# A change to a kernel

A Trainium2 kernel in raw Bass. Each change is traced through the code before it is run; then its result is given, and at the end why.

## The inputs

From the reference program:

~~~python
D_MODEL = 1024
BATCH = 1
SEQ = 512
DEPTH = 1
N_MIXERS = 2
N_ATTN_LAYERS = (DEPTH + N_MIXERS - 1) // N_MIXERS
N_FOURIER_LAYERS = DEPTH // N_MIXERS
N_DIFF_HEADS = 8
DIFF_HEAD_DIM = D_MODEL // N_DIFF_HEADS // 2
DIFF_V_DIM = 2 * DIFF_HEAD_DIM
Q_BLOCK = 128
N_FOURIER_GROUPS = 4
FOURIER_GROUP_DIM = D_MODEL // N_FOURIER_GROUPS
N_EXPERT_GROUPS = 4
EXPERTS_PER_GROUP = 4
N_EXPERTS = N_EXPERT_GROUPS * EXPERTS_PER_GROUP
EXPERT_TOP_K = 2
D_EXPERT = D_MODEL // 2
N_ADA = 6
ADA_INIT_SCALE = 0.5
EPS = 1e-6
DEPTH_2 = 2
N_ATTN_HEADS = 8
HEAD_DIM = D_MODEL // 16
ATTN_DIM = N_ATTN_HEADS * HEAD_DIM
FORGET_BIAS_MEAN = 3.0
POOL_WINDOWS = (2, 4, 8, 16)
N_POOL_GROUPS = len(POOL_WINDOWS)
POOL_GROUP_DIM = D_MODEL // 8
POOL_DIM = N_POOL_GROUPS * POOL_GROUP_DIM
EVEN_IN_DIM = 3 * ATTN_DIM + N_ATTN_HEADS + POOL_DIM
EVEN_MIX_DIM = ATTN_DIM + POOL_DIM
CONV_DIM = D_MODEL
CONV_WIDTH = 31
D_FF = 2816
FFN_CONV_WIDTH = 3
N_EVEN = (DEPTH_2 + 1) // 2
def setup_inputs(seed=0):
    out = dict(first_inputs(seed))
    for name, value in second_inputs(seed + 1).items():
        if name != "x":
            out[name + "_2"] = value
    return out
def setup_inputs(seed=0):
    import zlib
    import numpy as np
    out = dict(_drawn_inputs(seed))
    spreads = {}
    factors = {'norm_mix': 5.969,
     'norm_ffn': 4.306,
     'attn_lam_q1': 200.0,
     'attn_lam_k1': 53.16,
     'attn_lam_q2': 8.0,
     'attn_lam_k2': 8.0,
     'attn_subln': 6.316,
     'router_group_b': 8.0,
     'router_expert_b': 8.0,
     'even_q_norm_g_2': 6.118,
     'even_k_norm_g_2': 4.964,
     'odd_dw_b_2': 3.254,
     'odd_ln_b_2': 6.627,
     'ffn_conv_b_2': 3.172}
    for name, (base, spread) in spreads.items():
        noise = np.random.default_rng([zlib.crc32(name.encode()), seed]).standard_normal(out[name].shape)
        drawn = base * np.exp(spread * noise) if base else spread * noise
        out[name] = __import__('jax').numpy.asarray(drawn.astype(out[name].dtype))
    for name, factor in factors.items():
        out[name] = (out[name] * factor).astype(out[name].dtype)
    return out
~~~

## The kernel

This version passes the check below. Parts that the changes do not touch are left out, as marked.

~~~python
from contextlib import ExitStack
import concourse.bass as bass
from concourse import mybir
F32 = mybir.dt.float32
F32R = mybir.dt.float32r
I32 = mybir.dt.int32
U32 = mybir.dt.uint32
ALU = mybir.AluOpType
ACT = mybir.ActivationFunctionType
AX = mybir.AxisListType
P = 128
T = 512
NT = T // P
D = 1024
KC = D // P
H = 8
DH = 64
NE = 16
NG = 4
# ... lines 20 to 22 left out
FC = FF // P
WIN = (2, 4, 8, 16)
TAPS = 31
SLOTS = 4
AHEAD = 2
RING = 12
# ... lines 29 to 32 left out
MEAN = 6
SUMMED = KC - 2
LATE = 2
COPIES = 2 * NE - LATE
# ... lines 37 to 42 left out
A_GROUPS = 32 // SLOTS
STREAM_B = 180
POOL_TAPS = 9
SHIFTS = 4
GROUPS = P // 32
PE_SETS = 3
# ... lines 49 to 54 stand in the diff
ON_FRESH = (3, 5, 7, 9)
CONV_I = 24
LAM_INIT = 0.2
Q2, K2, U2, OUT2 = 4, 5, 6, 16
GSTEPS = NT * H
SPREAD_AFTER = {15: 4, 16: 5, 18: 6, 19: 7}
# ... lines 61 to 73 left out
CONST = Cols([("eps", 1), ("eps2", 1), ("one", 1), ("pick", NT * P), ("ident", P), ("upto", P), ("before", P), ("dist", 2 * T - P), ("causal", P),
# ... lines 75 to 81 left out
class Stream:
    def __init__(self, sem, name, src, raw, hi, lo, loaded=None, before=0):
        self.src, self.raw, self.hi, self.lo = src, raw, hi, lo
        self.loaded = [sem(f"{name}_loaded{s}") for s in range(SLOTS)] if loaded is None else loaded
        self.before = before
        self.hi_done = sem(f"{name}_hi_done")
        self.lo_done = sem(f"{name}_lo_done")
        self.used = sem(f"{name}_used")
    def load(self, sp, i, c, src_i=None):
        s = c % SLOTS
        j = i if src_i is None else src_i
        src = self.src[j:j + 1, s] if isinstance(j, int) else self.src[bass.ds(j, 1), s]
        sp.wait_ge(self.lo_done, i * SLOTS + (c + 1))
        sp.dma_start(self.raw[:, s, :], src).then_inc(self.loaded[s], 16)
    def split_hi(self, act, i, c):
        s = c % SLOTS
        act.wait_ge(self.loaded[s], i * 16 + (self.before + 16 * (c // SLOTS + 1)))
        act.wait_ge(self.used, i * SLOTS + (c + 1))
        act.activation(self.hi[:, s, :], self.raw[:, s, :], ACT.Copy).then_inc(self.hi_done, 1)
    def split_lo(self, dve, i, c):
        s = c % SLOTS
        dve.wait_ge(self.hi_done, i * SLOTS + (c + 1))
        dve.tensor_tensor(self.lo[:, s, :], self.raw[:, s, :], self.hi[:, s, :].bitcast(F32),
                          ALU.subtract).then_inc(self.lo_done, 1)
    def ready(self, pe, i, c):
# ... lines 107 to 112 left out
class ExpertStream:
    def __init__(self, sem, src, ring, hi, lo, loaded):
        self.src, self.ring, self.hi, self.lo = src, ring, hi, lo
        self.loaded = loaded
        self.hi_done = sem("m_hi_done")
        self.lo_done = sem("m_lo_done")
        self.used = sem("m_used")
    def load(self, sp, base, i, c):
        sp.wait_ge(self.lo_done, base + (c + 1))
        src = self.src[i:i + 1, c] if isinstance(i, int) else self.src[bass.ds(i, 1), c]
        sp.dma_start(self.ring[:, c], src).then_inc(self.loaded[c][0], 16)
    def split_hi(self, act, base, lap, c):
        loaded, before = self.loaded[c % RING]
        act.wait_ge(loaded, lap * 16 + (before + 16 * (c // RING + 1)))
        act.wait_ge(self.used, base + (c + 1))
        act.activation(self.hi[c % PARTS_M], self.ring[:, c % RING], ACT.Copy).then_inc(self.hi_done, 1)
    def split_lo(self, dve, base, c):
        dve.wait_ge(self.hi_done, base + (c + 1))
        dve.tensor_tensor(self.lo[c % PARTS_M], self.ring[:, c % RING], self.hi[c % PARTS_M].bitcast(F32),
                          ALU.subtract).then_inc(self.lo_done, 1)
    def ready(self, pe, base, c):
# ... lines 134 to 138 left out
def build(nc, a, out):
    ctx = ExitStack()
    with ctx:
        def sb(name, shape, dt=F32, stack=ctx):
            return stack.enter_context(nc.sbuf_tensor(name, shape, dt))
        def sem(name):
# ... lines 145 to 155 left out
        with ExitStack() as st:
            tmp = sb("tmp", [P, 4, T], stack=st)
# ... lines 158 to 172 left out
        std, rstd = junk[:, 0], junk[:, 1]
# ... lines 174 to 205 left out
        with ExitStack() as st:
# ... lines 207 to 220 left out
            r_kept = const[:, CONST["before"].start:CONST["before"].start + T]
            sel = const[:, CONST["before"].start:CONST["dist"].stop].rearrange("p (h c) -> p h c", h=H)
# ... lines 223 to 229 left out
        with ExitStack() as st:
            with ExitStack() as st2:
                act_out = sb("act_out", [P, KC, T], stack=st2)
            blocks = act_out[:].rearrange("p k (n c) -> p (k n) c", c=32)
            c_lo = sb("c_lo", [P, KC, T], F32R, stack=st)
            c_hi = sb("c_hi", [P, KC, T], F32R, stack=st)
            conv = sb("conv", [P, KC, T], stack=st)
# ... lines 237 to 242 stand in the diff
        with ExitStack() as st:
            with ExitStack() as st2:
                sb("h_tok_at", [P, KC * T], stack=st2)
                h_tok = sb("h_tok", [P, NT, D], stack=st2)
            y_tok = sb("y_tok", [P, 2, NT, D], stack=st)
            e_x0 = sb("e_x0", [P, D], stack=st)
# ... lines 249 to 256 left out
            e_y0 = sb("e_y0", [P, D], stack=st)
            m_hi = sb("m_hi", [P, PARTS_M - SLOTS, 1024], F32R, stack=st)
            m_lo = sb("m_lo", [P, PARTS_M - SLOTS, 1024], F32R, stack=st)
            e_x = [e_x0, sb("e_x1", [P, D], stack=st)]
            e_y = [e_y0, sb("e_y1", [P, D], stack=st)]
# ... lines 262 to 277 left out
            std_of = tmp[:, 0].rearrange("p (t c) -> p t c", t=NT)
# ... lines 279 to 285 left out
        h_dram = nc.dram_tensor("h_dram", (T, D), F32, kind="Internal").ap()
        s_dram = nc.dram_tensor("s_dram", (1, D), F32, kind="Internal").ap()
        y_dram = nc.dram_tensor("y_dram", (2 * T + LATE, D), F32, kind="Internal").ap()
        c_dram = nc.dram_tensor("c_dram", (H, T), F32, kind="Internal").ap()
        ps = ctx.enter_context(nc.psum_tensor("ps", [P, 8, T], F32))
        SSQ, RB = 7, 6
        def o_bank(h):
            return SSQ if h < 5 or h == H - 1 else h - 5
        def s_bank(g):
            return 0 if g >= CARRY else g % 2 * 2
        def p_bank(m):
# ... lines 297 to 302 stand in the diff
            return g // 8, g % 2, g % 8 // 2
        def turned_at(t):
            return (0, 2, 4, 0)[t]
        R_AT = 2 * P
        LAM_AT = T - 2
        STEPS = NT * H
# ... lines 309 to 312 left out
        def C(name, i=0, w=None):
            s = CONST[name]
            return const[:, s] if w is None else const[:, s.start + i:s.start + i + w]
        def PR(name, i=0, w=None):
            s = PARAM[name]
            return param[:, s] if w is None else param[:, s.start + i:s.start + i + w]
# ... lines 319 to 322 left out
        sa = Stream(sem, "a", a["w_a"], raw, w_hi, w_lo)
        def sems(names):
            return [sem(n) for n in names.split()]
        in_const, in_x, in_x1, in_param, in_c = sems("in_const in_x in_x1 in_param in_c")
        in_ada = [sem(f"in_ada{f}") for f in range(KC)]
        in_late = [sem(f"in_late{s}") for s in range(SLOTS)]
        sb_ = Stream(sem, "b", a["w_b"], raw, w_hi, w_lo, in_late, 16 * KC)
        fetched = [sem(f"fetched{s}") for s in range(2)]
        sm = ExpertStream(sem, a["w_m"], ring, [w_hi[:, s] for s in range(SLOTS)] + [m_hi[:, s] for s in range(PARTS_M - SLOTS)],
# ... lines 332 to 336 left out
        late_done = sem("late_done")
        x_new, sq_done, sq_free = sems("x_new sq_done sq_free")
        std_done, rstd_done, rms_step, rb_done = sems("std_done rstd_done rms_step rb_done")
        t_done, hhi_done, hlo_done = sems("t_done hhi_done hlo_done")
# ... lines 341 to 357 left out
        out_sem = sem("out_sem")
# ... lines 359 to 361 left out
        wf_done = sem("wf_done")
        f_step, f_exp = sems("f_step f_exp")
        negc_done, glu_zero = ones_done, rb_copied
        sel_done = sem("sel_done")
        c_stored, c_spread = in_c, y_loaded
        win_step, mix_step, mixed_done, pool_mm = sems("win_step mix_step mixed_done pool_mm")
        g_ck, g_nck, g_s, g_free, g_nm, g_exp, g_r, g_p = sems(
            "g_ck g_nck g_s g_free g_nm g_exp g_r g_p")
        g_tr, g_pt, g_o, g_hi, g_lo = sems("g_tr g_pt g_o g_hi g_lo")
        tap0, tap1, conv_done, silu2, gv_done, ghi_done, glo_done, down_done = sems(
            "tap0 tap1 conv_done silu2 gv_done ghi_done glo_done down_done")
# ... lines 373 to 378 stand in the diff
        def shifted_rows(p, g, first, sets):
            n = SHIFTS * (sets - 1) + T
            rows = glu[32 * g:32 * (g + 1), p, first:first + n]
            return shifted[:, p, g, 0:n], bass.AP(rows.tensor, rows.offset, [rows.ap[0], [1, SHIFTS], rows.ap[1]])
        block = ctx.enter_context(nc.Block())
        @block.sync
        def _(sp):
# ... lines 386 to 419 left out
            sp.dma_start(shift_read[:], s_dram.broadcast_to([P, D])).then_inc(shift_in, 16)
# ... lines 421 to 469 left out
            def shift_rows_of(q, p, first, sets, groups=GROUPS):
                sp.wait_ge(glu_done, q + 3)
                for g in range(groups):
                    sp.dma_start(*shifted_rows(p, g, first, sets)).then_inc(shifted_in[p], 16)
# ... lines 474 to 493 left out
        def _(act):
            norm = [0]
            def rms_square(n, j, k, ready=None, src=x, sem=x_new):
                if j == 0:
                    sqrt_table()
                if ready is not None:
                    act.wait_ge(sem, ready + j + 1)
                act.wait_ge(sq_free, KC * n + j + 1)
                act.activation(tmp[:, j % 4], src[:, k], ACT.Square).then_inc(sq_done, 1)
            def squares_of_both(ready):
                for j, k in enumerate(LAST_FIRST):
                    act.wait_ge(x_new, ready + j + 1)
                    act.wait_ge(sq_free, KC * 2 + max(4, 2 * j - 2))
                    act.activation(tmp[:, j % 4], x[:, k], ACT.Square).then_inc(sq_done, 1)
            def sqrt_table():
                act.activation(scrap[:, 0:1], ones[:, 0:1], ACT.Sqrt)
            def rms_squares(n, ready=None, src=x, order=range(KC), sem=x_new):
                for j, k in enumerate(order):
                    rms_square(n, j, k, ready, src, sem)
            def gained_hi(k, f, ready):
                act.wait_ge(x_new, ready + k + 1)
                act.activation(h_hi[:, k], x[:, k], ACT.Copy, scale=PR("ffn_norm", f * KC + k, 1)).then_inc(hhi_done, 1)
# ... lines 516 to 525 left out
            def rms_std(n):
                act.wait_ge(sq_free, 4 + KC * (n + 1))
                act.activation(std, ps[:, sum_bank(n), 0:P], ACT.Sqrt, bias=C("eps"), scale=1.0 / D).then_inc(std_done, 1)
# ... lines 529 to 579 left out
            def exps(g, half):
                act.wait_ge(nm_ready, g + 1)
                act.activation(at_p[:, g % 2 * 2 + half], at_p[:, g % 2 * 2 + half], ACT.Exp,
                               bias=at_nm[:, g % 2, half:half + 1],
# ... lines 584 to 734 left out
            def square_qk(i, key):
                bank = 5 if key else 3 if i else SSQ
# ... lines 737 to 739 left out
                act.activation(sq2[:, key], ps[:, bank], ACT.Square).then_inc(b_sq, 1)
            def ln_qk(i, key):
                act.wait_ge(b_ms, 2 * i + key + 1)
                bank = SSQ if i else 2 + key
                act.activation(sq2[:, key], ps[:, bank], ACT.Ln, bias=C("eps")).then_inc(b_ln, 1)
# ... lines 745 to 747 left out
            def evict_u(i):
                sb_.multiplied(act, 0, U2 + 3 * i)
                act.activation(u2[:, i, 16:], ps[:, 1], ACT.Copy).then_inc(u2_done, 1)
            def pooled_hi(g):
                act.wait_ge(pool_mm, g + 1)
                act.activation(a_hi[:, NG + g], ps[:, SSQ], ACT.Copy, scale=PR("pool_scale", g, 1)).then_inc(hhi_done, 1)
            def first_neg_c():
                act.wait_ge(g_ck, 1)
                act.activation(nck[:, 0], ps[:, 0], ACT.Copy).then_inc(g_nck, 1)
            def g_exps(g):
                n = (head_step(g)[2] + 1) * P
                act.wait_ge(g_nm, g + 1)
                act.activation(tmp[:, g % 4, 0:n], tmp[:, g % 4, 0:n], ACT.Exp, bias=at_nm[:, g % 2, 0:1],
                               accum_out=at_sum[:, g % 2, 0:1]).then_inc(g_exp, 1)
            def g_turned(g):
                n = head_step(g)[2] + 1
                act.wait_ge(g_tr, g + 1)
                if g >= 2:
                    act.wait_ge(g_o, g // 2)
                act.activation(pt2[:, g % 2, 0:n].rearrange("p k c -> p (k c)"), ps[:, 4, 0:n * P], ACT.Copy)\
                   .then_inc(g_pt, 1)
            def g_out_hi(both):
                i, q = both // NT, both % NT
                act.wait_ge(g_o, both + 1)
                act.activation(a_hi[:, i, q * P:(q + 1) * P], ps[:, RB, 0:P], ACT.Copy).then_inc(g_hi, 1)
# ... lines 773 to 824 left out
            def ffn_act(f, n, t_at, i0, c0):
                rms_std(n)
                sb_.split_hi(act, i0, c0 + AHEAD)
                def up(it, first):
                    for c in range(SLOTS):
# ... lines 830 to 834 left out
                        act.activation(tmp[:, c], ps[:, c], ACT.Identity,
                                       scale=PR_at("ffn_w", it, 6, 3 * p + (f * 2 + val) * 3 * FC + 2),
                                       bias=PR_at("ffn_b", it, 2, p + (f * 2 + val) * FC)).then_inc(tap0, 1)
                        if val:
                            act.wait_ge(conv_done, it * 4 + (f * 2 * FC + 4 + c))
                            act.activation(tmp[:, c - 1], tmp[:, c - 1], ACT.Silu).then_inc(silu2, 1)
                            act.wait_ge(gv_done, it * 2 + (f * FC + p + 1))
                            at = slice(p, p + 1) if first else bass.ds(it * 2 + p, 1)
                            act.activation(gv_hi[:, at], tmp[:, c:c + 1], ACT.Copy).then_inc(ghi_done, 1)
# ... lines 844 to 858 left out
            def conv_act(it, first, last=False):
                for c in range(SLOTS):
                    if first and c == 1:
                        sb_.split_hi(act, 22, 2 + c + AHEAD)
                    if c % 2:
# ... lines 864 to 866 left out
                        act.activation(sig[:, p], ps[:, c], ACT.Sigmoid).then_inc(sig_done, 1)
# ... lines 868 to 873 left out
                        act.activation(part[:, p], glu[:, p, 0:T], ACT.Identity, bias=PR_at("dw_b", it, 2, p),
                                       scale=PR_at("dw_w", it, 2 * TAPS, p * TAPS)).then_inc(prod_done, 1)
                        for j in range(1, POOL_TAPS):
                            if j in SPLIT_AT:
                                sb_.split_hi(act, it + 22, 2 + c + 3 + SPLIT_AT.index(j))
                            n = p * (POOL_TAPS - 1) + j - 1
                            act.wait_ge(part_step, it * (2 * POOL_TAPS - 2) + (n + 1))
                            act.activation(prod[:, n % 4], glu[:, p, j:j + T], ACT.Copy,
                                           scale=PR_at("dw_w", it, 2 * TAPS, p * TAPS + j)).then_inc(prod_done, 1)
            conv_act(0, True)
# ... lines 884 to 891 stand in the diff
                act.activation(act_out[:, k], tmp[:, k % 4], ACT.Silu, bias=PR("ln_b", k, 1)).then_inc(ln_silu, 1)
                act.wait_ge(ln_silu, k + 1)
                act.activation(c_hi[:, k], act_out[:, k], ACT.Copy).then_inc(hhi_done, 1)
            split_and_square(sb_, 26, 2, KC, 8, 5 * KC, 1, gain=1)
            ffn_act(1, 8, 6 * KC, 28, 2)
        @block.tensor
        def _(pe):
            def rms_sum(n, k, src=None):
                pe.wait_ge(sq_done, KC * n + k + 1)
                sum_of(tmp[:, k % 4] if src is None else src[:, k], 0, k == 0, k == KC - 1, bank=sum_bank(n))
            def sum_of(sq, at, first, end, by=None, bank=SSQ, free=True):
                for t in range(NT):
                    last = pe.matmul(ps[32 * t:32 * (t + 1), bank, at:at + P], ones[:, 0:32] if by is None else by, sq[:, t * P:(t + 1) * P],
                                     start=first, stop=end, skip_group_check=True, tile_position=(0, 32 * t))
                if free:
                    last.then_inc(sq_free, 1)
            def rms_three(n, j):
                if j == SUMMED - 1:
                    pe.wait_ge(sq_free, 4 + KC * n + SUMMED)
                    sum_of(squares_of(n), 0, True, False, bank=sum_bank(n), free=False)
# ... lines 912 to 932 stand in the diff
            def parts_made(k, at):
                pe.wait_ge(hlo_done, at + k + 1)
            def product(dst, w, k, first, last, src_hi=None, src_lo=None):
                hi, lo = w
                a_hi = h_hi[:, k] if src_hi is None else src_hi
                a_lo = h_lo[:, k] if src_lo is None else src_lo
                pe.matmul(dst, hi, a_hi, start=first, stop=False, skip_group_check=True)
                pe.matmul(dst, hi, a_lo, start=False, stop=False, skip_group_check=True)
                return pe.matmul(dst, lo, a_hi, start=False, stop=last, skip_group_check=True)
            def two_products(i, c, banks, at=None, stream=sb_, between=None, src=None):
                stream.ready(pe, i, c + 1)
                for k in range(KC):
# ... lines 945 to 948 left out
                    for n in range(2):
                        last = product(ps[:, banks + n], stream.parts(c + n, k), k, k == 0, k == KC - 1,
                                       *(() if src is None else (src[0][:, k], src[1][:, k])))
# ... lines 952 to 959 left out
            pe.sem_inc(sa.used, SLOTS)
            pe.sem_inc(sq_free, 4)
# ... lines 962 to 964 left out
            pe.wait_ge(rstd_done, 1)
# ... lines 966 to 1013 left out
            def turn_o(h):
                if h == 0:
                    pe.wait_ge(acc_free, 2 * H)
                elif h < 5 or h == H - 1:
                    pe.wait_ge(hlo_done, KC + min(h, 5))
# ... lines 1019 to 1298 left out
            def mean_square(i, key):
# ... lines 1300 to 1306 left out
                bank = SSQ if i else 2 + key
# ... lines 1308 to 1314 left out
            def running_sum():
                pe.wait_ge(f_step, 4)
                first = True
                for t in range(NT):
                    for j in range(t + 1):
                        last = pe.matmul(ps[:, RB, (NT + t) * H:(NT + t + 1) * H], C("upto") if j == t else ones[:],
                                         fl[:, 4, j * H:(j + 1) * H], start=first, stop=(j == t), skip_group_check=True)
                        first = False
# ... lines 1323 to 1373 left out
            def out_part(m, k, last_k=False):
                if m not in began:
# ... lines 1376 to 1378 left out
                    elif m == 3:
                        pe.wait_ge(hlo_done, 3 * KC + NG)
# ... lines 1381 to 1386 left out
                else:
                    pe.wait_ge(hlo_done, 3 * KC + k - NG + 1)
# ... lines 1389 to 1448 left out
            def ffn_pe(f, n, h_at, i0, c0):
                def statistics(k):
# ... lines 1451 to 1453 left out
                    if k == KC - 1:
                        pe.wait_ge(rstd_done, n + 1)
# ... lines 1456 to 1501 left out
            def taps(it, p, last=False):
# ... lines 1503 to 1506 left out
                pe.wait_ge(sq_done, q + (MEAN * KC - 1))
                pe.wait_ge(blocks_done, 1 + (2 if last else 1))
                for n in range(sets):
                    for g in range(GROUPS):
                        done = pe.matmul(ps[32 * g:32 * (g + 1), 4 + p], blocks[:, at + (g * sets + n)],
                                         shifted[:, p, g, SHIFTS * n:SHIFTS * n + T], start=(n == 0), stop=(n == sets - 1),
                                         skip_group_check=True, tile_position=(0, 32 * g))
                done.then_inc(pe_taps, 1)
            def chunk_pair(it, first):
                if first:
                    two_products(22, 2, 0, lambda k: 4 * KC + NG)
                for c in range(2 if first else 0, SLOTS):
                    sb_.ready(pe, it + 22, 2 + c)
# ... lines 1520 to 1523 left out
                    if c == 1:
                        taps(it - 1, 1)
                    if c == 3:
                        taps(it, 0, it == KC // 2 - 1)
            pe.sem_inc(pe_taps, 2)
# ... lines 1529 to 1552 stand in the diff
                                             op0=ALU.mult, op1=ALU.mult).then_inc(t_done, 1)
                def lo(k):
                    dve.wait_ge(hhi_done, h_at + k + 1)
                    if bias is None:
                        ins = dve.tensor_tensor(h_lo[:, k], tmp[:, k % 4], h_hi[:, k].bitcast(F32), ALU.subtract)
                    else:
                        ins = dve.scalar_tensor_tensor(out=h_lo[:, k], in0=tmp[:, k % 4], scalar=bias(k),
                                                       in1=h_hi[:, k].bitcast(F32), op0=ALU.add, op1=ALU.subtract)
                    ins.then_inc(hlo_done, 1)
# ... lines 1562 to 1570 left out
            dve.sem_inc(sa.lo_done, SLOTS)
# ... lines 1572 to 1575 left out
            dve.tensor_scalar(subln[:], PR("subln"), 1.0 - LAM_INIT, None, ALU.mult).then_inc(lam_step, 1)
# ... lines 1577 to 1584 left out
            for k in range(KC):
# ... lines 1586 to 1589 left out
                dve.scalar_tensor_tensor(out=scale1[:, k:k + 1], in0=mod[:, KC + k:KC + k + 1], scalar=1.0,
                                         in1=PR("norm_mix", k, 1), op0=ALU.add, op1=ALU.mult).then_inc(mod_done, 1)
                if k == 0:
                    dve.wait_ge(rb_done, 1)
                    dve.tensor_copy(rb_kept[:], ps[:, RB]).then_inc(rb_copied, 1)
# ... lines 1595 to 1597 left out
                dve.scalar_tensor_tensor(out=tmp[:, k % 4], in0=x[:, k], scalar=scale1[:, k:k + 1], in1=rb_kept[:],
                                         op0=ALU.mult, op1=ALU.mult).then_inc(t_done, 1)
                sa.split_lo(dve, 0, k)
                dve.wait_ge(hhi_done, k + 1)
                dve.scalar_tensor_tensor(out=h_lo[:, k], in0=tmp[:, k % 4], scalar=mod[:, k:k + 1],
                                         in1=h_hi[:, k].bitcast(F32), op0=ALU.add, op1=ALU.subtract).then_inc(hlo_done, 1)
# ... lines 1604 to 1609 left out
            dve.tensor_tensor(neg_lam[:, 0:1], lam_exp[:, 1:2], lam_exp[:, 0:1], ALU.subtract).then_inc(lam_step, 1)
            dve.wait_ge(lam_step, 4)
            dve.tensor_scalar(neg_lam[:, 1:2], neg_lam[:, 0:1], LAM_INIT, None, ALU.subtract).then_inc(lam_step, 1)
# ... lines 1613 to 1629 left out
            def combined(g):
# ... lines 1631 to 1634 left out
                dve.reciprocal(at_r[:, s], at_sum[:, s]).then_inc(r_ready, 1)
# ... lines 1636 to 1648 left out
            def roots_of_o(h0, h1, n):
                dve.wait_ge(o_std_done, n)
                dve.reciprocal(o_r[:, :, h0:h1], o_std[:, :, h0:h1]).then_inc(o_r_done, 1)
# ... lines 1652 to 1656 left out
            def o_lo(h):
                dve.wait_ge(hhi_done, KC + h + 1)
                dve.scalar_tensor_tensor(out=h_lo[:, h], in0=ps[:, o_bank(h)], scalar=subln[:, 0:1],
                                         in1=h_hi[:, h].bitcast(F32), op0=ALU.mult, op1=ALU.subtract)\
                   .then_inc(hlo_done, 1)
# ... lines 1662 to 1895 left out
            dve.tensor_scalar(rms_t[:, 3], ps[:, SSQ, 0:P], C("eps"), None, ALU.mult).then_inc(rms_step, 1)
# ... lines 1897 to 1936 left out
            def normed_qk(i, key):
                bank = 5 if key else 3 if i else SSQ
# ... lines 1939 to 1955 left out
            def g_biased(g):
# ... lines 1957 to 1971 left out
                dve.scalar_tensor_tensor(out=at_nm[:, g % 2, 0:1], in0=at_m[:, g % 2, 0:1], scalar=c, in1=c, op0=ALU.add,
                                         op1=ALU.subtract, reverse1=True).then_inc(g_nm, 1)
            def g_normed(g):
                n = (head_step(g)[2] + 1) * P
                dve.wait_ge(g_exp, g + 1)
                dve.reciprocal(at_r[:, g % 2, 0:1], at_sum[:, g % 2, 0:1]).then_inc(g_r, 1)
# ... lines 1978 to 1980 left out
            def g_out_lo(both):
                i, cols = both // NT, slice(both % NT * P, (both % NT + 1) * P)
                dve.wait_ge(g_hi, both + 1)
                dve.tensor_tensor(a_lo[:, i, cols], ps[:, RB, 0:P], a_hi[:, i, cols].bitcast(F32), ALU.subtract).then_inc(g_lo, 1)
# ... lines 1985 to 2014 left out
            def gained_lo(k, f, h_at):
                dve.wait_ge(hhi_done, h_at + k + 1)
                dve.scalar_tensor_tensor(out=h_lo[:, k], in0=x[:, k], scalar=PR("ffn_norm", f * KC + k, 1),
                                         in1=h_hi[:, k].bitcast(F32), op0=ALU.mult, op1=ALU.subtract).then_inc(hlo_done, 1)
# ... lines 2019 to 2031 left out
            def ffn_dve(f, n, h_at, i0, c0):
                rms_spread(n)
                sb_.split_lo(dve, i0, c0 + AHEAD)
                dve.sem_inc(t_done, KC)
                dve.wait_ge(rb_done, n + 1)
                dve.tensor_copy(r_kept, ps[:, RB]).then_inc(r_kept_done, 1)
# ... lines 2038 to 2043 left out
                def up(it, first):
                    for c in range(SLOTS):
# ... lines 2046 to 2051 left out
                        for tap in (1, 0):
# ... lines 2053 to 2055 left out
                            dve.scalar_tensor_tensor(
                                out=tmp[:, c, back:], in0=ps[:, c, 0:T - back],
                                scalar=PR_at("ffn_w", it, 6, 3 * p + (f * 2 + val) * 3 * FC + tap),
                                in1=tmp[:, c, back:], op0=ALU.mult, op1=ALU.add).then_inc(tap1 if tap else conv_done, 1)
                        if val:
                            dve.wait_ge(silu2, it * 2 + (f * FC + p + 1))
                            dve.wait_ge(conv_done, it * 4 + (f * 2 * FC + 4 + c + 1))
                            dve.tensor_tensor(tmp[:, c], tmp[:, c - 1], tmp[:, c], ALU.mult).then_inc(gv_done, 1)
# ... lines 2064 to 2079 left out
            dve.sem_inc(conv_done, 4)
            dve.sem_inc(glo_done, 2)
# ... lines 2082 to 2084 left out
            dve.sem_inc(glu_done, 2)
            rms_spread(5)
            sb_.split_lo(dve, 22, 2 + AHEAD)
            dve.wait_ge(rb_done, 6)
# ... lines 2089 to 2091 left out
            def taps_dve(it, p):
                q = it * 2 + p
                own, fresh = ps[:, 4 + p:5 + p], ps[:, RB:RB + 1]
                before = {}
                dve.wait_ge(pe_taps, q + 3)
                for n in range(DVE_TAPS):
                    j = TAPS - DVE_TAPS + n
                    on = n in ON_FRESH
                    if on in before:
                        dve.wait_ge(dve_tap, q * DVE_TAPS + (before[on] + 1))
                    elif on:
                        dve.wait_ge(part_done, q + 3)
                    acc = fresh if on else own
                    src = part[:, p:p + 1] if on and on not in before else acc
                    if n in LO_AT:
                        sb_.split_lo(dve, it + 22, 2 + p * 2 + 6 + LO_AT.index(n))
                    dve.scalar_tensor_tensor(out=at(conv, q) if n == ON_FRESH[-1] else acc, in0=glu[:, p:p + 1, j:j + T], scalar=PR_at("dw_w", it, 2 * TAPS, p * TAPS + j),
                                             in1=src, op0=ALU.mult, op1=ALU.add).then_inc(dve_tap, 1)
                    before[on] = n
                dve.wait_ge(dve_tap, (q + 1) * DVE_TAPS)
                dve.tensor_tensor(at(conv, q), at(conv, q), own, ALU.add).then_inc(sq_done, 1)
            def next_taps():
                q, p = KC - 2, 0
                dve.wait_ge(part_done, q + 3)
                dve.scalar_tensor_tensor(out=conv[:, q], in0=glu[:, p, TAPS - 2:TAPS - 2 + T], scalar=PR("dw_w", q * TAPS + TAPS - 2, 1),
                                         in1=part[:, p], op0=ALU.mult, op1=ALU.add).then_inc(dve_tap, 1)
                dve.wait_ge(pe_taps, q + 3)
                dve.scalar_tensor_tensor(out=ps[:, 4], in0=glu[:, p, TAPS - 1:TAPS - 1 + T], scalar=PR("dw_w", q * TAPS + TAPS - 1, 1),
# ... lines 2120 to 2125 stand in the diff
                dve.wait_ge(sq_done, MEAN * KC + KC - 1)
                for n in range(LAST_TAPS):
                    j = TAPS - LAST_TAPS + n
                    src, w, acc = glu[:, p, j:j + T], PR("dw_w", q * TAPS + j, 1), fresh[n % 2]
                    if n >= 2:
                        dve.wait_ge(dve_tap, before + n - 1)
                        ins = dve.scalar_tensor_tensor(out=conv[:, q] if n == LAST_TAPS - 1 else acc, in0=src, scalar=w, in1=acc,
                                                       op0=ALU.mult, op1=ALU.add)
                    elif n:
                        ins = dve.tensor_scalar(acc, src, w, None, ALU.mult)
# ... lines 2136 to 2144 stand in the diff
                for c in range(SLOTS):
                    if first and c == 1:
                        sb_.split_lo(dve, 22, 2 + c + AHEAD)
                    if c % 2:
                        p = c // 2
                        q = it * 2 + p
                        dve.wait_ge(sig_done, q + 1)
                        dve.wait_ge(part_done, q + 1)
                        dve.tensor_tensor(glu[:, p, TAPS - 1:], ps[:, c - 1], sig[:, p], ALU.mult).then_inc(glu_done, 1)
                        if first and p == 0:
# ... lines 2155 to 2158 left out
                        elif p:
                            taps_dve(it, 0)
                        elif not first:
                            taps_dve(it - 1, 1)
            conv_pair(0, True)
            with dve.Fori(1, KC // 2 - 1) as it:
# ... lines 2165 to 2187 stand in the diff
        def _(pool):
            def settle(slot):
                return pool.tensor_tensor(pool_carrier[:, slot:slot + 1], C("one"), C("one"), ALU.mult)
            def add_squares(n):
                total = squares_of(n)
                for j in range(1, SUMMED):
                    pool.wait_ge(sq_done, KC * n + j + 1)
                    if j > 1:
                        pool.wait_ge(sq_free, 4 + KC * n + j)
                    pool.tensor_tensor(total, tmp[:, 0] if j == 1 else total, tmp[:, j % 4], ALU.add).then_inc(sq_free, 2 if j == 1 else 1)
            pool.wait_ge(ada_step, 2 * 6)
            pool.memset(o[:, NT - 1], 0.0).then_inc(zeroed, 1)
            pool.sem_inc(idx_ready, 1)
# ... lines 2201 to 2240 left out
            with pool.Fori(0, n_rounds) as r:
                pool.wait_ge(slot_idx, r * 3 + 3)
                done = r * COPIES
# ... lines 2244 to 2270 left out
            def window(g, d):
                n, w = g * (g + 1) // 2 + d, 2 ** d
                src = u2[:, g] if d == 0 else win[:, g] if (g - d) % 2 else win_tmp[:]
# ... lines 2274 to 2287 left out
            pool.sem_inc(part_done, 2)
            pool.sem_inc(part_step, 4)
# ... lines 2290 to 2296 left out
            def summed(it, p):
                for j in range(1, POOL_TAPS):
                    n = p * (POOL_TAPS - 1) + j - 1
                    pool.wait_ge(prod_done, it * (2 * POOL_TAPS) + (p * POOL_TAPS + j + 1))
                    pool.wait_ge(part_step, it * (2 * POOL_TAPS - 2) + (n + 4))
                    pool.tensor_tensor(part[:, p], prod[:, n % 4], part[:, p], ALU.add).then_inc(part_step, 1)
                pool.wait_ge(part_step, it * (2 * POOL_TAPS - 2) + (p * (POOL_TAPS - 1) + (POOL_TAPS - 1) + 4))
                settle(p).then_inc(part_done, 1)
            with pool.Fori(0, KC // 2 - 1) as it:
# ... lines 2306 to 2311 stand in the diff
    p, c = np.arange(P)[:, None], np.arange(32)[None, :]
    w = w.reshape(TAPS, KC, GROUPS, 32)
    def of(q, first, sets):
        return w[first:first + SHIFTS * sets, q].reshape(sets, SHIFTS, GROUPS, 32).transpose(3, 1, 2, 0).reshape(P, -1)
    return np.concatenate([(p // SHIFTS == c).astype(np.float32)] + [of(q, POOL_TAPS, PE_SETS) for q in range(KC - 2)]
                          + [of(KC - 2, POOL_TAPS, NEXT_SETS), of(KC - 1, 0, LAST_SETS)], 1)
# ... lines 2318 to 2320 left out
def constants():
# ... lines 2322 to 2326 left out
    f[:, CONST["before"]] = p < c
# ... lines 2328 to 2419 left out
~~~

## The check

Each version is built for the chip and then run in the instruction-level simulator with its race detector on. The run must end, and the outputs must be finite and agree with the reference within bounds. A version can fail by a data race, a semaphore race, a deadlock, NaN or inf, wrong values, a read of memory that it has not written, or a refusal by the build. The simulator fills memory that was never written with NaN and refuses most reads of bytes that still belong to an earlier tile. The race detector takes semaphore waits and drains, with what follows from them, as order. Queue order serves between TensorE's matmuls and transposes, except in the row-tile case below; on another engine it does not order a compute instruction's write after an earlier compute instruction's read, whatever the distance. It also counts as data races, when nothing orders them, two engines on one PSUM bank and 32-partition quadrant, reads included; two matmuls from different row tiles of one tiling mode into one bank and quadrant; and two Pool instructions in which different Q7 cores both read or both write the same 16 partitions, the cores being counted from each operand's start partition. A wait on an engine's compute instruction covers its earlier compute instructions. Most reads of SBUF or PSUM bytes last written under another tensor's name are refused, padding included.

## Change 1, to the kernel above

~~~diff
--- before.py
+++ after.py
@@ -49,6 +49,7 @@
 NEXT_SETS = 5
 LAST_SETS = 6
 DVE_TAPS = TAPS - POOL_TAPS - SHIFTS * PE_SETS
+POOL_CENTRES, CENTRED, BEFORE_LAST = 4, [0, 4, 5, 1, 6, 2, 3, 7], 3
 LAST_TAPS = TAPS - SHIFTS * LAST_SETS
 SPLIT_AT = (4, 6)
 LO_AT = (4, 7)
@@ -237,6 +238,7 @@
             prod = sb("prod", [P, 4, T], stack=st)
             sig = sb("sig", [P, 2, T], stack=st)
             part = sb("part", [P, 2, T], stack=st)
+            m_kept, d_mean, d_mean_sq, d_var = sig[:, 0], part[:, 1, 0:P], part[:, 1, P:2 * P], part[:, 1, 2 * P:3 * P]
             shifted = sb("shifted", [P, 2, GROUPS, SHIFTS * (LAST_SETS - 1) + T], stack=st)
             glu = sb("glu", [P, 2, TAPS - 1 + T], stack=st)
             taps_w = sb("taps_w", [P, 32 + GROUPS * (PE_SETS * (KC - 2) + NEXT_SETS + LAST_SETS)], stack=st)
@@ -297,6 +299,8 @@
             return 2 + m if m < 2 else 4 + m % 2
         def squares_of(n):
             return {4: win_tmp[:, 0:T], 8: prod[:, 0]}[n]
+        def square_at(j):
+            return tmp[:, j] if j < 4 else prod[:, j - 4]
         def sum_bank(n):
             return 2 if n == 4 else SSQ
         def head_step(g):
@@ -373,6 +377,7 @@
         z_done, r_kept_done = sems("z_done r_kept_done")
         pe_taps = sem("pe_taps")
         taps_in, blocks_done = w2_in, sel_done
+        m_spread, d_squared, m_rows, d_new = g_tr, g_pt, g_nm, g_exp
         shifted_in = [sem(f"shifted_in{p}") for p in range(2)]
         sig_done, glu_done, dve_tap, prod_done, part_step, part_done, centred, ln_silu = sems(
             "sig_done glu_done dve_tap prod_done part_step part_done centred ln_silu")
@@ -884,8 +889,20 @@
             with act.Fori(1, KC // 2 - 1) as it:
                 conv_act(it, False)
             conv_act(KC // 2 - 1, False, True)
-            rms_squares(7, ready=0, src=conv, sem=centred)
-            rms_std(7)
+            sqrt_table()
+            act.wait_ge(m_spread, GSTEPS + 1)
+            act.activation(m_kept, ps[:, 0], ACT.Copy).then_inc(d_squared, 1)
+            for j, k in enumerate(CENTRED):
+                if k < POOL_CENTRES:
+                    act.wait_ge(d_new, GSTEPS + k + 1)
+                elif k < KC - 1:
+                    act.wait_ge(centred, k - POOL_CENTRES + 1)
+                else:
+                    act.wait_ge(sq_done, KC * (MEAN + 1))
+                act.activation(square_at(j), conv[:, k], ACT.Square).then_inc(d_squared, 1)
+            act.sem_inc(sq_done, KC)
+            act.wait_ge(m_rows, GSTEPS + 3)
+            act.activation(std, d_var, ACT.Sqrt, bias=C("eps")).then_inc(std_done, 1)
             sb_.split_hi(act, 26, 2 + AHEAD)
             for k in range(KC):
                 act.wait_ge(t_done, 5 * KC + k + 1)
@@ -912,21 +929,20 @@
                 elif j >= SUMMED:
                     pe.wait_ge(sq_done, KC * n + j + 1)
                     sum_of(tmp[:, j % 4], 0, False, j == KC - 1, bank=sum_bank(n))
-            def spread(rows, bank):
+            def spread(rows, bank, done=rb_done):
                 for t in range(NT):
                     last = pe.matmul(ps[:, bank, t * P:(t + 1) * P], C("pick", t * P, P), rows, start=True, stop=True,
                                      skip_group_check=True)
-                last.then_inc(rb_done, 1)
+                last.then_inc(done, 1)
             def unread(n):
                 for _ in range(n):
                     pe.matmul(ps[:, 2], C("ident"), const[:, 0:T], start=True, stop=True, skip_group_check=True)
             def rms_sums(n, src=None, first=0):
                 for k in range(first, KC):
-                    if k == KC - 1 and n != MEAN:
+                    if k == KC - 1:
                         unread(1)
                     rms_sum(n, k, src)
-                if n != MEAN:
-                    unread(2)
+                unread(2)
                 pe.wait_ge(rstd_done, n + 1)
                 spread(rstd, RB)
                 unread(4)
@@ -1529,24 +1545,32 @@
             chunk_pair(0, True)
             for it in range(1, KC // 2):
                 chunk_pair(it, False)
-            for k in range(KC - 2):
+            for k in range(KC - 1):
                 rms_sum(MEAN, k, conv)
             pe.wait_ge(glu_done, KC + 2)
-            unread(2)
+            unread(1)
+            pe.wait_ge(m_rows, GSTEPS + 1)
+            spread(rstd, 0, m_spread)
             taps(KC // 2 - 1, 1, True)
-            rms_sums(MEAN, src=conv, first=KC - 2)
-            rms_sums(7)
+            for j in range(KC):
+                if j == BEFORE_LAST:
+                    pe.wait_ge(sq_done, KC * (MEAN + 1))
+                    sum_of(conv[:, KC - 1], 0, True, True)
+                pe.wait_ge(d_squared, GSTEPS + 1 + j + 1)
+                sum_of(square_at(j), 0, j == 0, j == KC - 1, bank=1)
+            pe.wait_ge(rstd_done, MEAN + 1)
+            spread(d_mean, 3)
+            unread(1)
+            pe.wait_ge(rstd_done, 8)
+            spread(rstd, RB)
+            unread(4)
             project(26, 2, 5 * KC, 8, 5 * KC + NG)
             ffn_pe(1, 8, 6 * KC + NG, 28, 2)
         @block.vector
         def _(dve):
-            def rms_spread(n, mean=False):
-                if mean:
-                    dve.wait_ge(sq_free, 4 + KC * (n + 1))
-                    dve.tensor_scalar(rstd, ps[:, SSQ, 0:P], 1.0 / D, None, ALU.mult).then_inc(rstd_done, 1)
-                else:
-                    dve.wait_ge(std_done, n + 1 - (n > MEAN))
-                    dve.reciprocal(rstd, std).then_inc(rstd_done, 1)
+            def rms_spread(n):
+                dve.wait_ge(std_done, n + 1 - (n > MEAN))
+                dve.reciprocal(rstd, std).then_inc(rstd_done, 1)
             def normalise(h_at, gain, bias=None, after={}):
                 def chunk(k):
                     dve.scalar_tensor_tensor(out=tmp[:, k % 4], in0=x[:, k], scalar=gain(k), in1=ps[:, RB],
@@ -2120,6 +2144,8 @@
                                          in1=ps[:, 4], op0=ALU.mult, op1=ALU.add).then_inc(dve_tap, 1)
                 dve.wait_ge(dve_tap, q * DVE_TAPS + 2)
                 dve.tensor_tensor(conv[:, q], conv[:, q], ps[:, 4], ALU.add).then_inc(sq_done, 1)
+            def less_mean(k, bank=0):
+                dve.tensor_tensor(conv[:, k], conv[:, k], ps[:, bank], ALU.subtract).then_inc(centred, 1)
             def last_taps():
                 q, p, before = KC - 1, 1, (KC - 2) * DVE_TAPS + 2
                 fresh = ps[:, RB], ps[:, 4]
@@ -2136,9 +2162,18 @@
                     else:
                         ins = dve.tensor_scalar(acc, src, w, PR("dw_b", q, 1), ALU.mult, ALU.add)
                     ins.then_inc(dve_tap, 1)
+                    if n == 1:
+                        dve.wait_ge(sq_free, 4 + KC * MEAN + KC - 1)
+                        dve.tensor_scalar(rstd, ps[:, SSQ, 0:P], 1.0 / (D - P), None, ALU.mult).then_inc(m_rows, 1)
                 dve.wait_ge(dve_tap, before + LAST_TAPS)
                 dve.tensor_tensor(conv[:, q], conv[:, q], fresh[1], ALU.add).then_inc(dve_tap, 1)
+                dve.wait_ge(d_squared, GSTEPS + 1)
+                less_mean(POOL_CENTRES)
                 dve.wait_ge(dve_tap, before + LAST_TAPS + 1)
+                dve.tensor_tensor(conv[:, q], conv[:, q], ps[:, 0], ALU.subtract).then_inc(dve_tap, 1)
+                for k in range(POOL_CENTRES + 1, KC - 1):
+                    less_mean(k)
+                dve.wait_ge(dve_tap, before + LAST_TAPS + 2)
                 dve.wait_ge(pe_taps, q + 3)
                 dve.tensor_tensor(conv[:, q], conv[:, q], ps[:, 5], ALU.add).then_inc(sq_done, 1)
             def conv_pair(it, first, last=False):
@@ -2165,23 +2200,31 @@
                 conv_pair(it, False)
             conv_pair(KC // 2 - 1, False, True)
             last_taps()
-            rms_spread(MEAN, mean=True)
+            dve.wait_ge(sq_free, 4 + KC * (MEAN + 1) + BEFORE_LAST)
+            dve.tensor_scalar(d_mean, ps[:, SSQ, 0:P], 1.0 / D, None, ALU.mult).then_inc(rstd_done, 1)
+            dve.wait_ge(rstd_done, MEAN + 1)
+            dve.tensor_tensor(d_mean_sq, d_mean, d_mean, ALU.mult).then_inc(m_rows, 1)
+            dve.wait_ge(m_rows, GSTEPS + 2)
+            dve.wait_ge(sq_free, 4 + KC * (MEAN + 2))
+            dve.scalar_tensor_tensor(out=d_var, in0=ps[:, 1, 0:P], scalar=1.0 / D, in1=d_mean_sq,
+                                     op0=ALU.mult, op1=ALU.subtract).then_inc(m_rows, 1)
+            rms_spread(7)
             dve.wait_ge(rb_done, MEAN + 1)
+            for k in range(2):
+                less_mean(k, 3)
+            dve.wait_ge(rb_done, 8)
             for k in range(KC):
-                dve.tensor_tensor(conv[:, k], conv[:, k], ps[:, RB], ALU.subtract).then_inc(centred, 1)
-            rms_spread(7)
+                if k >= 4:
+                    dve.wait_ge(ln_silu, k - 3)
+                dve.wait_ge(centred, KC - 1 - POOL_CENTRES + k + 1)
+                dve.scalar_tensor_tensor(out=tmp[:, k % 4], in0=conv[:, k], scalar=PR("ln_g", k, 1), in1=ps[:, RB],
+                                         op0=ALU.mult, op1=ALU.mult).then_inc(t_done, 1)
+                if k + 2 < KC:
+                    less_mean(k + 2, 3)
+                if k == 1:
+                    dve.wait_ge(hhi_done, 5 * KC + NG + 1)
+                    dve.tensor_tensor(c_lo[:, 0], act_out[:, 0], c_hi[:, 0].bitcast(F32), ALU.subtract).then_inc(hlo_done, 1)
             sb_.split_lo(dve, 26, 2 + AHEAD)
-            dve.wait_ge(rb_done, 8)
-            for k in range(KC + 2):
-                if k < KC:
-                    if k >= 4:
-                        dve.wait_ge(ln_silu, k - 3)
-                    dve.scalar_tensor_tensor(out=tmp[:, k % 4], in0=conv[:, k], scalar=PR("ln_g", k, 1), in1=ps[:, RB],
-                                             op0=ALU.mult, op1=ALU.mult).then_inc(t_done, 1)
-                if k >= 2:
-                    dve.wait_ge(hhi_done, 5 * KC + NG + k - 1)
-                    dve.tensor_tensor(c_lo[:, k - 2], act_out[:, k - 2], c_hi[:, k - 2].bitcast(F32), ALU.subtract)\
-                       .then_inc(hlo_done, 1)
             add_projected(26, 2, 1)
             ffn_dve(1, 8, 6 * KC + NG, 28, 2)
         @block.gpsimd
@@ -2306,6 +2349,13 @@
                 for p in range(2):
                     summed(it, p)
             summed(KC // 2 - 1, 0)
+            pool.wait_ge(d_squared, GSTEPS + 1)
+            for k in range(POOL_CENTRES):
+                pool.tensor_tensor(conv[:, k], conv[:, k], m_kept, ALU.subtract).then_inc(d_new, 1)
+            for k in range(1, KC):
+                pool.wait_ge(hlo_done, 5 * KC + NG + k)
+                pool.wait_ge(hhi_done, 5 * KC + NG + k + 1)
+                pool.tensor_tensor(c_lo[:, k], act_out[:, k], c_hi[:, k].bitcast(F32), ALU.subtract).then_inc(hlo_done, 1)
             add_squares(8)
 def tap_blocks(w):
     import numpy as np
~~~

### Trace

1. Diff, in order.
 - Constants `POOL_CENTRES=4`, `CENTRED`, `BEFORE_LAST=3`.
 - Views `m_kept` on sig[:,0], and `d_mean`, `d_mean_sq`, `d_var` on part[:,1].
 - `square_at(j)`: tmp slots 0-3, then prod slots 0-3.
 - Aliases `m_spread=g_tr`, `d_squared=g_pt`, `m_rows=g_nm`, `d_new=g_exp`, all based at GSTEPS=32.
 - ACT: copies bank 0 to `m_kept`, makes eight squares, then `sem_inc(sq_done, KC)`, then std from `d_var`.
 - PE: seven sums in SSQ, a spread to bank 0, the taps, squares summed in bank 1, conv[:,7] summed in SSQ, `d_mean` spread to bank 3, rstd spread to RB.
 - DVE: provisional mean, centring of chunks 4 to 7, statistics, a new normalise loop that reads bank 3 and RB.
 - Pool: centring of chunks 0 to 3, and c_lo for k=1..7.

2. Is the arithmetic sound, given that `sum_of(conv[:, KC - 1], 0, True, True)` restarts SSQ? The first seven chunks are centred on their own mean (1/(D-P)), so their sum is zero. The mean of all the differences is then the sum over chunk 7 divided by D, which is `d_mean`. `d_var` is E[d²] less `d_mean`². DVE read the old SSQ before `m_rows` 33, and PE waits on that before restarting. The formula holds.

3. sq_free. Seven mean sums take it to 4+48+7=59, the value DVE waits for. Squares j=0,1,2 and the chunk-7 sum give 63, which is 4+56+BEFORE_LAST. Five more squares give 68=4+KC*8, both the `d_var` wait and the base of norm 8. The counts agree.

4. sq_done. DVE reaches 56 with chunk 7. ACT waits for 56 at j=7 before its `sem_inc` of 8 to 64, so no earlier wait can be met by it. PE's wait of 56 at j=3 is met by DVE alone. rstd_done goes 7 (`d_mean`) and 8; rb_done goes 7 (bank 3) and 8 (RB). These match.

5. Could the start of this section deadlock? DVE waits for sq_free 59 inside `last_taps` at n=1, and PE needs sq_done 55 for that, which `next_taps` has given. PE needs `m_rows` 33, which follows at once, and spreads into bank 0. ACT copies it and raises d_squared to 33, and DVE and Pool go on. PE meanwhile runs the last taps into bank 5. No cycle.

6. Buffers. Pool's first `d_new` comes after its last `summed`, so ACT's prod writes at j=4..7 follow Pool's reads. sig[:,0] was last read for glu, and PE waited for `glu_done` 10 before the spread. The normalise loop overwrites tmp only after sq_free 68. Bank 0 is read by ACT first, and DVE waits for d_squared 33. part[:,1] was last used for q=5. Each access is ordered.

7. centred. `less_mean` of 4, 5, 6 gives 3, and ACT waits for 1, 2, 3. Then chunks 0 and 1 give 5. Trip k waits for 4+k: 4 at k=0, 5 at k=1, 6 at k=2 (from trip 0), and 11 at k=7 from trip 5. Each DVE read after write has its wait.

8. c_lo and hlo_done. DVE makes c_lo[:,0] at k==1 and raises hlo_done to 45. Pool waits for 45, 46, ..., and for hhi_done 46, ..., so the increments are serial. c_lo lies on the bytes of act_out, and each chunk is read as act_out before it is overwritten in place. The operands are SBUF, which Pool may access.

9. Who else touches bank 3 while DVE reads it? `less_mean(k + 2, 3)` runs at the end of trips 0 to 5. Trip 1 does `less_mean(3, 3)` and then raises hlo_done to 45. Trips 2, 3, 4 and 5 still read `ps[:, 3]` for chunks 4, 5, 6 and 7. In the old code DVE read only RB and SBUF in this loop.

10. After `spread(rstd, RB)` and `unread(4)`, which writes bank 2, PE enters `project(26, 2, 5 * KC, 8, 5 * KC + NG)`. Its body is left out. What is printed: `p_bank` gives banks 2 and 3 for m=0,1 and 4,5 alternating after. `two_products` takes a `src` pair and runs k outermost, with both `ps[:, banks + n]` inside. `parts_made(k, at)` waits for hlo_done at+k+1. With at=44, k=0 needs only 45.

11. Is PE held by the weights? The pair needs stream positions 26*4+2=106 and 107. `taps_dve(2, 1)` splits 24*4+10=106 and, next, 107, well before. The split moved to the end of the loop is 108, which the first pair does not need. So the stream does not hold PE.

12. If the first pair runs k outermost on `p_bank`'s banks 2 and 3, PE's k=0 matmul writes bank 3 once hlo_done is 45, while DVE has four reads of bank 3 to come. No printed wait orders those reads before it. The Trainium skill's PSUM page says that two engines on one bank and quadrant collide, with wrong data. If project took one m at a time, bank 3 would come only after hlo_done 52, which follows chunk 7's normalise, and the access would be ordered. The `src` parameter fits c_hi/c_lo, and the 2, 3, then 4, 5 bank order fits a pair followed by singles.

13. Weighing: the counts and buffers of steps 2 to 8 close. The remaining danger is DVE's reads of bank 3 in trips 2 to 5 against a first write of bank 3 by the projection, if hlo_done 45 releases one. With the deciding body left out, the printed signs favour the paired form, so the forecast is a data race on that PSUM bank, with a pass as the alternative.

Verdict before the run: it fails with a data race (chance of passing: 36 in 100).

### Result

The version passed the check. It also gave the right result on a Trainium2 chip.

## Why change 1 passed

A near version failed with a data race:

~~~text
PsumBankConflict: PSUM bank conflict (core 0): PE WRITE(ps) and the earlier DVE READ(ps) both use PSUM bank 7, partitions 0-31, and nothing orders them: the earlier instruction is DVE instruction #1522 and engine PE is only synchronized with DVE instructions through #1521.
Prior Instruction I-10997 : DVE TensorScalarPtr wait:S[sq_free]>=60 out=[dt.float32@part_set+512:[[1024, 128], [1, 128]]] in=[dt.float32@ps_set+3584:[[4096, 128], [1, 128]], 0.0009765625] op0=AluOpType.mult reverse0=False op1=AluOpType.bypass reverse1=False apply_transpose=False is_tensor_scalar_addr=False is_scalar_tensor_tensor=False is_tensor_tensor_scan=False negate_second_output=False  update:S[rstd_done]++1
[cut]
~~~

From that version to this one:

~~~diff
--- before.py
+++ after.py
@@ -2201,5 +2201,5 @@
             conv_pair(KC // 2 - 1, False, True)
             last_taps()
-            dve.wait_ge(sq_free, 4 + KC * (MEAN + 1))
+            dve.wait_ge(sq_free, 4 + KC * (MEAN + 1) + BEFORE_LAST)
             dve.tensor_scalar(d_mean, ps[:, SSQ, 0:P], 1.0 / D, None, ALU.mult).then_inc(rstd_done, 1)
             dve.wait_ge(rstd_done, MEAN + 1)
~~~

The place most likely to break is the second use of bank SSQ. `sq_free` stands at 4 + 48 + 7 = 59 after seven mean sums. PE then issues the square sums j = 0, 1, 2 (60, 61, 62), then `sum_of(conv[:, KC - 1], 0, True, True)` into SSQ (63), then the other five (68). `d_mean` must therefore wait for 63, which `4 + KC * (MEAN + 1) + BEFORE_LAST` gives.

The near version waits for 60, which the first square sum meets, so the DVE read of bank 7 (offset 3584 = 7 × 512) is unordered with the chunk-7 sum. The message shows exactly that wait, and PE synchronized with DVE only through #1521. That is likely the add raising `sq_done` to 56, on which PE waits before the sum. The message does not name the PE instruction; the chunk-7 sum at t = 0 (partitions 0-31) is likely.

The rule comes from the message and the Trainium skill's PSUM page: two engines may not be on one bank and quadrant unordered. An early read would also take the old, seven-chunk sum.

In the passing version the matmul's increment orders its write before the read.

The trace in hindsight. Step 13 went wrong, on signs that step 12 had gathered. "If the first pair runs k outermost" was a condition, yet step 13 turned it into the forecast with "the printed signs favour the paired form". Those signs do not show a write of bank 3: `two_products` writes `banks` and the one after it, the call in `project` that would give `banks` is not printed, and no printed line ties `project` to `p_bank(m)`.

Step 12 had already stated the ordered case. With one m at a time, bank 3 is first written after `hlo_done` 52. That needs `hhi_done` 52, hence `t_done` of trip 7, hence all `less_mean(k + 2, 3)` reads, which end in trip 5. The passing run reports no conflict on bank 3, so no write of bank 3 was left unordered with those reads; the body of `project`, which would show how, is not printed. The four remaining reads were counted correctly.

Step 3 closed the real risk by count, 63, but never asked which increment a wait of 60 would be met by. The other counts hold on recount.

To carry over. When sums into two PSUM banks share one counting semaphore, list its increments in issue order and check that each reader's wait value is reached only by the sum it reads. A suspicion that rests on an assumed loop order and an assumed bank should not outweigh counts that close.
